# Transposed projections: accumulation layout of the high/low split products in PSUM and their evacuation

A Trainium2 kernel in Tile, reviewed for correctness before it was run.

## The reference

~~~python
import jax, jax.numpy as jnp
from jax import lax
import numpy as np
D_MODEL = 2048
BATCH = 1
SEQ = 256
DEPTH = 1
MEM_LEN = 256
HEAD_DIM = 128
MOBA_HEADS = 8
MOBA_W = MOBA_HEADS * HEAD_DIM
MOBA_BLOCK = 256
MOBA_TOPK = 3
MOBA_Q_CHUNK = 64
GMLP_GROUPS = 4
GMLP_W = GMLP_GROUPS * HEAD_DIM
GMLP_CHUNK = 128
MEM_HEADS = 4
MEM_W = MEM_HEADS * HEAD_DIM
D_MIX = MOBA_W + GMLP_W + MEM_W
IN_SPLITS = (MOBA_W, MOBA_W, MOBA_W, MOBA_W, GMLP_W, GMLP_W, GMLP_W, MEM_W, MEM_W)
D_IN = sum(IN_SPLITS)
IN_SPLIT_POINTS = tuple(int(c) for c in np.cumsum(IN_SPLITS)[:-1])
ROPE_THETA = 10000.0
LN_EPS = 1e-5
DEEPNORM_ALPHA = (2.0 * DEPTH) ** 0.25
DEEPNORM_BETA = (8.0 * DEPTH) ** -0.25
NEG_INF = -1e30
kernel_name = "hymba_moba_gmlp_memxattn_deepnorm"
def layer_norm(x, g, b):
    xf = x.astype(jnp.float32)
    mu = xf.mean(-1, keepdims=True)
    var = jnp.square(xf - mu).mean(-1, keepdims=True)
    return ((xf - mu) * lax.rsqrt(var + LN_EPS) * g.astype(jnp.float32) + b.astype(jnp.float32)).astype(x.dtype)
def rope(x, positions):
    half = HEAD_DIM // 2
    inv_freq = ROPE_THETA ** (-jnp.arange(half, dtype=jnp.float32) / half)
    ang = positions.astype(jnp.float32)[..., None] * inv_freq
    cos = jnp.cos(ang)[:, :, None, :]
    sin = jnp.sin(ang)[:, :, None, :]
    xf = x.astype(jnp.float32)
    x1, x2 = xf[..., :half], xf[..., half:]
    return jnp.concatenate([x1 * cos - x2 * sin, x2 * cos + x1 * sin], axis=-1).astype(x.dtype)
def moba_attention(q, k, v):
    b, s, h, d = q.shape
    s_pad = -(-s // MOBA_BLOCK) * MOBA_BLOCK
    pad = ((0, 0), (0, s_pad - s), (0, 0), (0, 0))
    q, k, v = (jnp.pad(t, pad).transpose(0, 2, 1, 3) for t in (q, k, v))
    nb = s_pad // MOBA_BLOCK
    n_sel = min(MOBA_TOPK, nb)
    kb = k.reshape(b, h, nb, MOBA_BLOCK, d)
    vb = v.reshape(b, h, nb, MOBA_BLOCK, d)
    k_mean = kb.astype(jnp.float32).mean(axis=3)
    q_block = jnp.arange(s_pad) // MOBA_BLOCK
    gate = jnp.einsum('bhsd,bhnd->bhsn', q.astype(jnp.float32), k_mean)
    past = jnp.arange(nb)[None, :] < q_block[:, None]
    gate = jnp.where(past, gate, NEG_INF)
    _, sel_idx = lax.top_k(gate, n_sel)
    sel_valid = sel_idx < q_block[:, None]
    scale = d ** -0.5
    bi = jnp.arange(b)[:, None, None, None]
    hi = jnp.arange(h)[None, :, None, None]
    key_off = jnp.arange(MOBA_BLOCK)
    q_off = jnp.arange(MOBA_Q_CHUNK)
    n_keys_sel = n_sel * MOBA_BLOCK
    def chunk(c):
        start = c * MOBA_Q_CHUNK
        q_c = lax.dynamic_slice_in_dim(q, start, MOBA_Q_CHUNK, axis=2)
        idx_c = lax.dynamic_slice_in_dim(sel_idx, start, MOBA_Q_CHUNK, axis=2)
        val_c = lax.dynamic_slice_in_dim(sel_valid, start, MOBA_Q_CHUNK, axis=2)
        blk = start // MOBA_BLOCK
        k_own = lax.dynamic_index_in_dim(kb, blk, axis=2, keepdims=False)
        v_own = lax.dynamic_index_in_dim(vb, blk, axis=2, keepdims=False)
        k_sel = kb[bi, hi, idx_c]
        v_sel = vb[bi, hi, idx_c]
        l_sel = jnp.einsum('bhqd,bhqnkd->bhqnk', q_c, k_sel).astype(jnp.float32) * scale
        l_sel = jnp.where(val_c[..., None], l_sel, NEG_INF).reshape(b, h, MOBA_Q_CHUNK, n_keys_sel)
        l_own = jnp.einsum('bhqd,bhkd->bhqk', q_c, k_own).astype(jnp.float32) * scale
        causal = (blk * MOBA_BLOCK + key_off)[None, :] <= (start + q_off)[:, None]
        l_own = jnp.where(causal, l_own, NEG_INF)
        p = jax.nn.softmax(jnp.concatenate([l_sel, l_own], axis=-1), axis=-1).astype(v.dtype)
        p_sel = p[..., :n_keys_sel].reshape(b, h, MOBA_Q_CHUNK, n_sel, MOBA_BLOCK)
        p_own = p[..., n_keys_sel:]
        return (jnp.einsum('bhqnk,bhqnkd->bhqd', p_sel, v_sel)
                + jnp.einsum('bhqk,bhkd->bhqd', p_own, v_own))
    out = lax.map(chunk, jnp.arange(s_pad // MOBA_Q_CHUNK))
    out = out.transpose(1, 0, 3, 2, 4).reshape(b, s_pad, h, d)
    return out[:, :s]
def gmlp_spatial_gate(u, v, ln_g, ln_b, w_s, b_s):
    u = jax.nn.gelu(u)
    v = layer_norm(jax.nn.gelu(v), ln_g, ln_b)
    b, s, _ = v.shape
    v = v.reshape(b, s // GMLP_CHUNK, GMLP_CHUNK, GMLP_GROUPS, HEAD_DIM)
    tril = jnp.tril(jnp.ones((GMLP_CHUNK, GMLP_CHUNK), dtype=bool))
    w = jnp.where(tril, w_s, 0)
    mixed = jnp.einsum('gts,bnsgc->bntgc', w, v) + b_s.T[None, None, :, :, None]
    return u * mixed.reshape(b, s, GMLP_W)
def memory_attention(q, mem_k, mem_v):
    logits = jnp.einsum('bshd,bmhd->bhsm', q, mem_k).astype(jnp.float32) * (HEAD_DIM ** -0.5)
    p = jax.nn.softmax(logits, axis=-1).astype(mem_v.dtype)
    return jnp.einsum('bhsm,bmhd->bshd', p, mem_v)
def setup_inputs(seed: int = 0) -> dict:
    key = jax.random.key(seed)
    ks = jax.random.split(key, 12)
    f32 = jnp.float32
    x = jax.random.normal(ks[0], (BATCH, SEQ, D_MODEL), f32)
    mem = jax.random.normal(ks[1], (BATCH, MEM_LEN, D_MODEL), f32)
    positions = jnp.broadcast_to(jnp.arange(SEQ, dtype=jnp.int32), (BATCH, SEQ))
    w_in = jax.random.normal(ks[2], (DEPTH, D_MODEL, D_IN), f32) * D_MODEL ** -0.5
    w_mem_kv = jax.random.normal(ks[3], (DEPTH, D_MODEL, 2 * MEM_W), f32) * D_MODEL ** -0.5
    gmlp_ln_g = 1.0 + 0.02 * jax.random.normal(ks[4], (DEPTH, GMLP_W), f32)
    gmlp_ln_b = 0.02 * jax.random.normal(ks[5], (DEPTH, GMLP_W), f32)
    gmlp_w_s = jax.random.normal(ks[6], (DEPTH, GMLP_GROUPS, GMLP_CHUNK, GMLP_CHUNK), f32) * GMLP_CHUNK ** -0.5
    gmlp_b_s = 1.0 + 0.1 * jax.random.normal(ks[7], (DEPTH, GMLP_GROUPS, GMLP_CHUNK), f32)
    w_out = jax.random.normal(ks[8], (DEPTH, D_MIX, D_MODEL), f32) * (D_MIX ** -0.5) * DEEPNORM_BETA
    ln_g = 1.0 + 0.02 * jax.random.normal(ks[9], (DEPTH, D_MODEL), f32)
    ln_b = 0.02 * jax.random.normal(ks[10], (DEPTH, D_MODEL), f32)
    return {"x": x, "mem": mem, "positions": positions, "w_in": w_in, "w_mem_kv": w_mem_kv,
            "gmlp_ln_g": gmlp_ln_g, "gmlp_ln_b": gmlp_ln_b, "gmlp_w_s": gmlp_w_s,
            "gmlp_b_s": gmlp_b_s, "w_out": w_out, "ln_g": ln_g, "ln_b": ln_b}
def reference(x, mem, positions, w_in, w_mem_kv, gmlp_ln_g, gmlp_ln_b, gmlp_w_s, gmlp_b_s,
              w_out, ln_g, ln_b):
    b, s, _ = x.shape
    for l in range(DEPTH):
        proj = jnp.einsum('bsd,de->bse', x, w_in[l])
        q_mo, k_mo, v_mo, g_mo, u_gm, v_gm, g_gm, q_me, g_me = jnp.split(proj, IN_SPLIT_POINTS, axis=-1)
        q_mo = rope(q_mo.reshape(b, s, MOBA_HEADS, HEAD_DIM), positions)
        k_mo = rope(k_mo.reshape(b, s, MOBA_HEADS, HEAD_DIM), positions)
        v_mo = v_mo.reshape(b, s, MOBA_HEADS, HEAD_DIM)
        y_mo = moba_attention(q_mo, k_mo, v_mo).reshape(b, s, MOBA_W) * jax.nn.silu(g_mo)
        y_gm = gmlp_spatial_gate(u_gm, v_gm, gmlp_ln_g[l], gmlp_ln_b[l], gmlp_w_s[l], gmlp_b_s[l]) * jax.nn.silu(g_gm)
        mem_k, mem_v = jnp.split(jnp.einsum('bmd,de->bme', mem, w_mem_kv[l]), 2, axis=-1)
        y_me = memory_attention(q_me.reshape(b, s, MEM_HEADS, HEAD_DIM),
                                mem_k.reshape(b, MEM_LEN, MEM_HEADS, HEAD_DIM),
                                mem_v.reshape(b, MEM_LEN, MEM_HEADS, HEAD_DIM)).reshape(b, s, MEM_W) * jax.nn.silu(g_me)
        y = jnp.concatenate([y_mo, y_gm, y_me], axis=-1)
        sub = jnp.einsum('bse,ed->bsd', y, w_out[l])
        x = layer_norm(DEEPNORM_ALPHA * x + sub, ln_g[l], ln_b[l])
    return x
_first_inputs = setup_inputs
def setup_inputs(seed=0):
    import zlib
    import numpy as np
    out = dict(_first_inputs(seed))
    spreads = {}
    factors = {'mem': 3.779,
     'w_mem_kv': 3.753,
     'gmlp_ln_g': 8.0,
     'gmlp_ln_b': 8.0,
     'gmlp_b_s': 5.847,
     'ln_g': 2.789,
     'ln_b': 2.86}
    for name, (base, spread) in spreads.items():
        noise = np.random.default_rng([zlib.crc32(name.encode()), seed]).standard_normal(out[name].shape)
        drawn = base * np.exp(spread * noise) if base else spread * noise
        out[name] = __import__('jax').numpy.asarray(drawn.astype(out[name].dtype))
    for name, factor in factors.items():
        out[name] = (out[name] * factor).astype(out[name].dtype)
    return out
_narrow_inputs = setup_inputs
def setup_inputs(seed=0):
    out = dict(_narrow_inputs(seed))
    wider = {'gmlp_ln_g': 12.0, 'gmlp_ln_b': 12.0, 'ln_g': 3.13, 'ln_b': 3.14}
    for name, times in wider.items():
        mean = out[name].mean()
        out[name] = (mean + times * (out[name] - mean)).astype(out[name].dtype)
    return out
_drawn_inputs = setup_inputs
def setup_inputs(seed=0):
    import zlib
    import numpy as np
    out = dict(_drawn_inputs(seed))
    spreads = {}
    factors = {}
    for name, (base, spread) in spreads.items():
        noise = np.random.default_rng([zlib.crc32(name.encode()), seed]).standard_normal(out[name].shape)
        drawn = base * np.exp(spread * noise) if base else spread * noise
        out[name] = __import__('jax').numpy.asarray(drawn.astype(out[name].dtype))
    for name, factor in factors.items():
        out[name] = (out[name] * factor).astype(out[name].dtype)
    return out
~~~

## The kernel before

This version passed the check below.

~~~python
import math
from contextlib import ExitStack
import concourse.bass as bass
import concourse.tile as tile
from concourse import mybir
from concourse.masks import make_identity
from concourse._compat import with_exitstack
F32 = mybir.dt.float32
F32R = mybir.dt.float32r
I32 = mybir.dt.int32
BF16 = mybir.dt.bfloat16
AF = mybir.ActivationFunctionType
ALU = mybir.AluOpType
AX = mybir.AxisListType
P = 128
S = 256
D = 2048
KT = D // P
NT = S // P
HD = 128
NW = 512
ROPE_THETA = 10000.0
LN_EPS = 1e-5
ALPHA = 2.0 ** 0.25
SCALE = HD ** -0.5
NEG = -1e30
GELU_C = math.sqrt(2.0 / math.pi)
GELU_A = 0.044715
MAGIC = 1.5 * 2.0 ** 23
PI_F = 3.1415925
Q_MO, K_MO, V_MO, G_MO, U_GM, V_GM, G_GM, Q_ME, G_ME = 0, 8, 16, 24, 32, 36, 40, 44, 48
STREAM = [("N", "mem", 4 * P, NW)] + [("T", "mem", b) for b in range(4)]
STREAM += [("T", "in", Q_ME + b) for b in range(4)] + [("T", "in", G_ME + b) for b in range(4)]
for _g in range(2):
    STREAM.append(("N", "in", (V_MO + 4 * _g) * P, NW))
    for _h in range(4 * _g, 4 * _g + 4):
        STREAM += [("T", "in", K_MO + _h), ("T", "in", Q_MO + _h), ("T", "in", G_MO + _h)]
STREAM.append(("N", "in", V_GM * P, NW))
STREAM += [("T", "in", U_GM + b) for b in range(4)] + [("T", "in", G_GM + b) for b in range(4)]
OUT_ORDER = [0, 1, 2, 3, 4, 5, 6, 7, 12, 13, 14, 15, 8, 9, 10, 11]
OUT_COLS = [(0, 512), (512, 512), (1024, 512), (1536, 256), (1792, 256)]
STREAM += [("N", "out", c, w) for c, w in OUT_COLS]
FINISH = [(0, 512), (512, 512), (1024, 512), (1536, 256), (1792, 256)]
PIECE = 1024
LEAD = 3
N_WARM = 7
def pieces_of(item):
    width = P if item[0] == "T" else item[3]
    kts = PIECE // width
    return KT // kts, kts, width
def _two_pi_parts():
    parts, rest = [], 2.0 * math.pi
    for bits in (9, 9, 9, 9):
        ulp = 2.0 ** (math.floor(math.log2(rest)) - bits + 1)
        c = math.floor(rest / ulp) * ulp
        parts.append(c)
        rest -= c
    parts.append(rest)
    return parts
@with_exitstack
def hymba_layer(ctx: ExitStack, tc: tile.TileContext, xT, memT, x, pos, inv_freq, w, wsT, b_s,
                gln_g, gln_b, ln_g, ln_b, out):
    nc = tc.nc
    def pool(name, bufs, space=None):
        kw = {"space": space} if space is not None else {}
        return ctx.enter_context(tc.tile_pool(name=name, bufs=bufs, **kw))
    const = pool("const", 1)
    big = pool("big", 1)
    wp = pool("wp", 1)
    act = pool("act", 2)
    work = pool("work", 2)
    ps_acc = pool("ps_acc", 4, bass.MemoryType.PSUM)
    ps_side = pool("ps_side", 4, bass.MemoryType.PSUM)
    def f32(ap):
        return ap.bitcast(F32)
    def bcast(v, n):
        return bass.AP(tensor=v.tensor, offset=v.offset, ap=[[0, P], [1, n]])
    def split(hi, lo, src):
        nc.scalar.activation(hi, src, AF.Copy)
        nc.vector.tensor_tensor(out=lo, in0=src, in1=f32(hi), op=ALU.subtract)
    def mm3(o, a, b, start, stop):
        nc.tensor.matmul(o, a[0], b[0], start=start, stop=False)
        nc.tensor.matmul(o, a[0], b[1], start=False, stop=False)
        nc.tensor.matmul(o, a[1], b[0], start=False, stop=stop)
    zero = const.tile([P, NW], BF16, name="zero")
    nc.vector.memset(zero, 0.0)
    idle = ps_side.tile([P, NW], F32, tag="side", name="idle")
    for _ in range(N_WARM):
        nc.tensor.matmul(idle, zero[:, :P], zero, start=True, stop=True)
    pieces = []
    for i, item in enumerate(STREAM):
        n, kts, width = pieces_of(item)
        for j in range(n):
            pieces.append((i, j, kts, width))
    first_piece = {}
    for n, (i, j, _, _) in enumerate(pieces):
        if j == 0:
            first_piece[i] = n
    ready, first = {}, {}
    def load_piece(n):
        if n >= len(pieces) or n in ready:
            return
        i, j, kts, width = pieces[n]
        raw = wp.tile([P, kts, width], F32, tag="wraw", name="wraw", bufs=6)
        hi = wp.tile([P, kts, width], F32R, tag="whi", name="whi", bufs=LEAD + 1)
        lo = wp.tile([P, kts, width], F32R, tag="wlo", name="wlo", bufs=LEAD + 1)
        src = w[n].rearrange("p (k n) -> p k n", k=kts)
        if n == 0:
            a = wp.tile([P, S], F32, tag="araw", name="araw0", bufs=3)
            nc.sync.dma_start(a, memT[:, 0, :])
            for c in range(0, width, S):
                nc.sync.dma_start(raw[:, 0, c:c + S], src[:, 0, c:c + S])
            first.update(a=a, w=raw[:, 0, :])
            load_act(memT, memX, 1, 1)
            nc.sync.dma_start(raw[:, 1, :], src[:, 1, :])
            split(hi[:, 1, :], lo[:, 1, :], raw[:, 1, :])
        else:
            nc.sync.dma_start(raw, src)
            split(hi, lo, raw)
        if n == 1:
            split(memX[:, 0, 0, :], memX[:, 0, 1, :], first["a"])
        if 0 < n < first_piece[1]:
            load_act(memT, memX, kts * n, kts)
        ready[n] = (hi, lo)
    memX = big.tile([P, KT, 2, S], F32R, tag="mem", name="memX")
    xX = big.tile([P, KT, 2, S], F32R, tag="x", name="xX")
    def load_act(src, dst, k0, n):
        raw = wp.tile([P, 2, S], F32, tag="araw", name="araw", bufs=3)
        nc.sync.dma_start(raw[:, :n, :], src[:, k0:k0 + n, :])
        split(dst[:, k0:k0 + n, 0, :], dst[:, k0:k0 + n, 1, :], raw[:, :n, :])
    slots, clock = {}, [0]
    def after(n, fn):
        slots.setdefault(clock[0] + n, []).append(fn)
    def pump():
        for fn in slots.pop(clock[0], []):
            fn()
        clock[0] += 1
    item = [0]
    def next_pieces(hook=None):
        i = item[0]
        item[0] += 1
        n, kts, width = pieces_of(STREAM[i])
        for j in range(n):
            for m in range(LEAD + 1):
                load_piece(first_piece[i] + j + m)
            if hook is not None:
                hook(j)
            yield j, kts, ready.pop(first_piece[i] + j)
    def proj_t(X, hook=None):
        assert STREAM[item[0]][0] == "T"
        acc = ps_acc.tile([P, 2, S], F32, tag="acc", name="acc")
        flat = acc.rearrange("p a s -> p (a s)")
        for j, kts, (hi, lo) in next_pieces(hook):
            for m in range(kts):
                k = j * kts + m
                nc.tensor.matmul(flat, hi[:, m, :], X[:, k].rearrange("p a s -> p (a s)"), start=k == 0, stop=False)
                nc.tensor.matmul(acc[:, 0, :], lo[:, m, :], X[:, k, 0, :], start=False, stop=k == KT - 1)
                if m % 4 == 3:
                    pump()
        part = work.tile([P, S], F32, tag="part", name="part")
        nc.scalar.activation(part, acc[:, 1, :], AF.Copy)
        r = work.tile([P, S], F32, tag="projT", name="projT")
        nc.vector.tensor_tensor(out=r, in0=acc[:, 0, :], in1=part, op=ALU.add)
        return r
    def proj_n(X, order=range(KT), hook=None, apart=False):
        assert STREAM[item[0]][0] == "N"
        width = STREAM[item[0]][3]
        acc = [ps_acc.tile([P, width], F32, tag="acc", name="acc") for _ in range(NT)]
        def tile_of(t, j, kts, hi, lo):
            for m in range(kts):
                k = order[j * kts + m]
                tk = slice(t * P, (t + 1) * P)
                mm3(acc[t], (X[:, k, 0, tk], X[:, k, 1, tk]), (hi[:, m, :], lo[:, m, :]),
                    j + m == 0, j * kts + m == KT - 1)
        held = []
        for j, kts, (hi, lo) in next_pieces(hook):
            held.append((j, kts, hi, lo))
            if apart:
                tile_of(0, j, kts, hi, lo)
                continue
            for m in range(kts):
                k = order[j * kts + m]
                if X is memX and k == 0:
                    for c in range(0, width, S):
                        for t in range(NT):
                            nc.tensor.matmul(acc[t][:, c:c + S], first["a"][:, t * P:(t + 1) * P],
                                             first["w"][:, c:c + S], start=c == 0, stop=False)
                    continue
                for t in range(NT):
                    tk = slice(t * P, (t + 1) * P)
                    mm3(acc[t], (X[:, k, 0, tk], X[:, k, 1, tk]), (hi[:, m, :], lo[:, m, :]),
                        j + m == 0, j * kts + m == KT - 1)
                pump()
        if apart:
            yield acc[0]
            for h in held:
                tile_of(1, *h)
            yield acc[1]
        else:
            yield from acc
    ident = const.tile([P, P], F32, name="ident")
    make_identity(nc, ident)
    causal = const.tile([P, 3, P], F32, name="causal")
    nc.gpsimd.memset(causal, 0.0)
    for b in (0, 2):
        nc.gpsimd.affine_select(out=causal[:, b, :], in_=causal[:, b, :], compare_op=ALU.is_ge, fill=NEG / SCALE,
                                base=0, pattern=[[-1, P]], channel_multiplier=1)
    cosT = const.tile([P, S], F32, name="cosT")
    sinT = const.tile([P, S], F32, name="sinT")
    def rotary():
        posi = work.tile([P, S], I32, tag="y", name="posi")
        nc.sync.dma_start(posi, bcast(pos, S))
        invf = const.tile([P, 1], F32, name="invf")
        nc.sync.dma_start(invf, inv_freq)
        a = work.tile([P, S], F32, tag="ropes", name="ang")
        m = work.tile([P, S], F32, tag="part", name="angm")
        n = work.tile([P, S], F32, tag="part", name="angn")
        r = work.tile([P, S], F32, tag="projT", name="angr")
        c = _two_pi_parts()
        big_c = [v * 2.0 ** 14 for v in c]
        def less(dst, src, mult, const_):
            nc.vector.scalar_tensor_tensor(out=dst, in0=mult, scalar=-const_, in1=src, op0=ALU.mult, op1=ALU.add)
        def near(dst, src, per):
            nc.vector.tensor_scalar(out=dst, in0=src, scalar1=1.0 / per, scalar2=MAGIC, op0=ALU.mult, op1=ALU.add)
            nc.vector.tensor_scalar(out=dst, in0=dst, scalar1=-MAGIC, scalar2=None, op0=ALU.add)
        nc.vector.tensor_copy(a, posi)
        nc.vector.tensor_scalar(out=a, in0=a, scalar1=invf, scalar2=None, op0=ALU.mult)
        near(m, a, 2.0 * math.pi * 2.0 ** 14)
        less(a, a, m, big_c[0])
        less(a, a, m, big_c[1])
        less(r, a, m, big_c[2])
        near(n, r, 2.0 * math.pi)
        less(a, a, n, c[0])
        less(a, a, m, big_c[2])
        less(a, a, n, c[1])
        less(a, a, m, big_c[3])
        less(a, a, n, c[2])
        less(a, a, m, big_c[4])
        less(a, a, n, c[3])
        less(a, a, n, c[4])
        nc.vector.tensor_scalar(out=a, in0=a, scalar1=PI_F, scalar2=-PI_F, op0=ALU.min, op1=ALU.max)
        nc.scalar.activation(sinT, a, AF.Sin)
        nc.scalar.activation(r, a, AF.Sin, scale=0.5)
        nc.vector.tensor_tensor(out=r, in0=r, in1=r, op=ALU.mult)
        nc.vector.tensor_scalar(out=cosT, in0=r, scalar1=-2.0, scalar2=1.0, op0=ALU.mult, op1=ALU.add)
        nc.vector.tensor_scalar(out=sinT[P // 2:], in0=sinT[P // 2:], scalar1=-1.0, scalar2=None, op0=ALU.mult)
    def split_pair(src, tag, hi=0):
        t = act.tile([P, 2, S], F32R, tag=tag, name=tag, bufs=4)
        split(t[:, hi, :], t[:, 1 - hi, :], src)
        return t
    def rope(q):
        half = P // 2
        sw = work.tile([P, S], F32, tag="ropes", name="ropes")
        nc.vector.tensor_tensor(out=sw[:half], in0=q[half:], in1=sinT[half:], op=ALU.mult)
        nc.vector.tensor_tensor(out=sw[half:], in0=q[:half], in1=sinT[:half], op=ALU.mult)
        nc.vector.tensor_tensor(out=q, in0=q, in1=cosT, op=ALU.mult)
        nc.vector.tensor_tensor(out=q, in0=q, in1=sw, op=ALU.add)
        return q
    def silu2(g, tag, bufs=2):
        th = work.tile([P, S], F32, tag="ropes", name="th")
        nc.scalar.activation(th, g, AF.Tanh, scale=0.5)
        o = act.tile([P, S], F32, tag=tag, name=tag, bufs=bufs)
        nc.vector.scalar_tensor_tensor(out=o, in0=th, scalar=1.0, in1=g, op0=ALU.add, op1=ALU.mult)
        return o
    def gelu2(g, width, out_):
        sq = work.tile([P, width], F32, tag="gl", name="gl")
        nc.scalar.activation(sq, g, AF.Square)
        nc.vector.tensor_scalar(out=sq, in0=sq, scalar1=GELU_A, scalar2=1.0, op0=ALU.mult, op1=ALU.add)
        nc.vector.tensor_tensor(out=sq, in0=sq, in1=g, op=ALU.mult)
        nc.scalar.activation(sq, sq, AF.Tanh, scale=GELU_C)
        nc.vector.scalar_tensor_tensor(out=out_, in0=sq, scalar=1.0, in1=g, op0=ALU.add, op1=ALU.mult)
        return out_
    def rsqrt(dst, var, eps):
        e = work.tile([P, 2], F32, tag="rsq", name="rsq")
        nc.vector.memset(e[:, 1:2], -0.5)
        nc.vector.tensor_scalar(out=e[:, 0:1], in0=var, scalar1=eps, scalar2=None, op0=ALU.add)
        nc.gpsimd.tensor_tensor(out=dst, in0=e[:, 0:1], in1=e[:, 1:2], op=ALU.pow)
    def values(acc, tag):
        r = []
        for t in range(NT):
            v = act.tile([P, 2, NW], F32R, tag=tag, name=tag, bufs=2)
            split(v[:, 0, :], v[:, 1, :], acc[t])
            r.append(v)
        return r
    def attention(q, k, v, h, gate, et, is_causal):
        wide = [P, 2 * P] if is_causal else [2 * P, 2 * P]
        at = [0, wide[0]]
        total = sum(wide)
        hd = slice(h * P, (h + 1) * P)
        st = {}
        def scores():
            sc = ps_side.tile([P, 2 * S], F32, tag="side", name="sc")
            kl, kh = k[:, 0, :], k[:, 1, :]
            for t in range(NT):
                qh, ql = (q[:, i, t * P:(t + 1) * P] for i in range(2))
                if is_causal and t == 0:
                    nc.tensor.matmul(sc[:, :S].rearrange("p (a b) -> p a b", a=2), qh, k[:, :, :P], start=True, stop=False)
                    nc.tensor.matmul(sc[:, P:S], ql, kh[:, :P], start=False, stop=True)
                else:
                    mm3(sc[:, t * S:(t + 1) * S], (qh, ql), (kh, kl), True, True)
            if is_causal:
                src = work.tile([P, total], F32, tag="gl", name="ms")
                nc.vector.tensor_tensor(out=src, in0=sc[:, P:], in1=causal.rearrange("p a b -> p (a b)"), op=ALU.add)
                nc.vector.tensor_tensor(out=src[:, :P], in0=sc[:, :P], in1=src[:, :P], op=ALU.add)
            else:
                src = sc
            stat = work.tile([P, 3, NT], F32, tag="stat", name="stat")
            p = work.tile([P, total // P, P], F32, tag="p", name="p")
            pf = p.rearrange("p a b -> p (a b)")
            for t in range(NT):
                nc.vector.reduce_max(stat[:, 0, t:t + 1], src[:, at[t]:at[t] + wide[t]], axis=AX.X)
            nc.vector.tensor_scalar(out=stat[:, 0, :], in0=stat[:, 0, :], scalar1=-SCALE, scalar2=None, op0=ALU.mult)
            for t in range(NT):
                ts_ = slice(at[t], at[t] + wide[t])
                nc.scalar.activation(pf[:, ts_], src[:, ts_], AF.Exp, bias=stat[:, 0, t:t + 1], scale=SCALE,
                                     accum_out=stat[:, 1, t:t + 1])
            nc.vector.reciprocal(stat[:, 2, :], stat[:, 1, :])
            for t in range(NT):
                ts_ = slice(at[t], at[t] + wide[t])
                nc.vector.tensor_scalar(out=pf[:, ts_], in0=pf[:, ts_], scalar1=stat[:, 2, t:t + 1], scalar2=0.5,
                                        op0=ALU.mult, op1=ALU.mult)
            st["p"] = p
        def turn():
            tp = ps_side.tile([P, total // P, P], F32, tag="side", name="ptp")
            blocks = [(0, 0), (1, 0), (1, 1)] if is_causal else [(0, 0), (1, 0), (0, 1), (1, 1)]
            for n, (t, b) in enumerate(blocks):
                nc.tensor.transpose(tp[:, n, :], st["p"][:, at[t] // P + b, :], ident)
            pT = work.tile([P, 2, 2 * S], F32R, tag="pT", name="pT")
            split(pT[:, 0, :total], pT[:, 1, :total], tp.rearrange("p a b -> p (a b)"))
            st["pT"] = pT
        def weigh():
            pv = ps_side.tile([P, 2 * S], F32, tag="side", name="pv")
            pT = st["pT"]
            y = work.tile([P, S], F32, tag="y", name="y")
            vh, vl = ([v[b][:, i, hd] for b in range(NT)] for i in range(2))
            if is_causal:
                last = slice(S, S + P)
                mm3(pv[:, :S], (vh[0], vl[0]), (pT[:, 0, :S], pT[:, 1, :S]), True, True)
                nc.tensor.matmul(pv[:, S:].rearrange("p (a b) -> p a b", a=2), vh[1], pT[:, :, last], start=True, stop=False)
                nc.tensor.matmul(pv[:, S:S + P], vl[1], pT[:, 0, last], start=False, stop=True)
                part = work.tile([P, P], F32, tag="part", name="pvp")
                nc.vector.reduce_sum(part, pv[:, P:].rearrange("p (a b) -> p b a", a=3), axis=AX.X)
                nc.vector.tensor_tensor(out=y[:, :P], in0=pv[:, :P], in1=gate[h][:, :P], op=ALU.mult)
                nc.vector.tensor_tensor(out=y[:, P:], in0=part, in1=gate[h][:, P:], op=ALU.mult)
            else:
                for b in range(NT):
                    src = slice(b * S, (b + 1) * S)
                    mm3(pv[:, :S], (vh[b], vl[b]), (pT[:, 0, src], pT[:, 1, src]), b == 0, b == NT - 1)
                nc.vector.tensor_tensor(out=y, in0=pv[:, :S], in1=gate[h], op=ALU.mult)
            split(yX[0][:, et, 0, :], yX[0][:, et, 1, :], y)
        after(6, scores)
        after(11, turn)
        after(14, weigh)
    yX = [None]
    mv = values(list(proj_n(memX)), "mv")
    mk = []
    for h in range(4):
        def hook(j, h=h):
            load_act(xT, xX, 4 * h + 2 * j, 2)
            if h == 0 and j == 0:
                rotary()
        mk.append(split_pair(proj_t(memX, hook), "mk", 1))
    qme = [split_pair(proj_t(xX), "qme") for _ in range(4)]
    yX[0] = big.tile([P, KT, 2, S], F32R, tag="mem", name="yX")
    gme = {}
    for h in range(4):
        attention(qme[h], mk[h], mv, h, gme, 12 + h, False)
        gme[h] = silu2(proj_t(xX), "gme", 4)
    late = {}
    def load_late():
        ws = act.tile([P, 4, P], F32, tag="vg", name="ws")
        nc.sync.dma_start(ws, wsT)
        for g in range(4):
            nc.gpsimd.affine_select(out=ws[:, g, :], in_=ws[:, g, :], compare_op=ALU.is_ge, fill=0.0,
                                    base=0, pattern=[[1, P]], channel_multiplier=-1)
        wsx = act.tile([P, 2, 4, P], F32R, tag="wsx", name="wsx", bufs=1)
        split(wsx[:, 0], wsx[:, 1], ws)
        bs = act.tile([P, 4, P], F32, tag="bs", name="bs", bufs=1)
        nc.sync.dma_start(bs, bass.AP(tensor=b_s.tensor, offset=b_s.offset, ap=[[0, P], [P, 4], [1, P]]))
        gg = act.tile([P, NW], F32, tag="gg", name="gg", bufs=1)
        nc.sync.dma_start(gg, bcast(gln_g, NW))
        gb = act.tile([P, NW], F32, tag="gb", name="gb", bufs=1)
        nc.sync.dma_start(gb, bcast(gln_b, NW))
        late.update(ws=wsx, bs=bs, gg=gg, gb=gb)
    for grp in range(2):
        v = values(list(proj_n(xX)), "v")
        for h in range(4):
            k = split_pair(rope(proj_t(xX)), "mk", 1)
            q = split_pair(rope(proj_t(xX)), "qme")
            gate = {}
            attention(q, k, v, h, gate, 4 * grp + h, True)
            gate[h] = silu2(proj_t(xX), "gmo")
        if grp == 0:
            load_late()
    vl = []
    for acc in proj_n(xX):
        g = gelu2(acc, NW, act.tile([P, NW], F32, tag="vg", name="vg", bufs=2))
        st = work.tile([P, 6], F32, tag="bn", name="bn")
        nc.vector.bn_stats(st, g)
        mvr = work.tile([P, 2], F32, tag="mvr", name="mvr")
        nc.vector.bn_aggr(mvr, st)
        rs = work.tile([P, 1], F32, tag="rs", name="rs")
        rsqrt(rs, mvr[:, 1:2], 4.0 * LN_EPS)
        nc.vector.scalar_tensor_tensor(out=g, in0=g, scalar=mvr[:, 0:1], in1=late["gg"], op0=ALU.subtract, op1=ALU.mult)
        nc.vector.scalar_tensor_tensor(out=g, in0=g, scalar=rs, in1=late["gb"], op0=ALU.mult, op1=ALU.add)
        vx = act.tile([P, 2, NW], F32R, tag="mv", name="vx")
        split(vx[:, 0, :], vx[:, 1, :], g)
        vl.append(vx)
    um = {}
    def mix(g):
        gs = slice(g * P, (g + 1) * P)
        pm = ps_side.tile([P, NT, 2, P], F32, tag="side", name="pm")
        w2 = late["ws"][:, :, g, :]
        for t in range(NT):
            nc.tensor.matmul(pm[:, t], vl[t][:, 0, gs], w2, start=True, stop=False)
            nc.tensor.matmul(pm[:, t, 0, :], vl[t][:, 1, gs], w2[:, 0, :], start=False, stop=True)
        o = um[g].rearrange("p (t n) -> p t n", t=NT)
        mixed = work.tile([P, NT, P], F32, tag="gl", name="mixed")
        nc.vector.tensor_tensor(out=mixed, in0=pm[:, :, 0, :], in1=late["bs"][:, g:g + 1, :].to_broadcast([P, NT, P]),
                                op=ALU.add)
        nc.vector.tensor_tensor(out=mixed, in0=pm[:, :, 1, :], in1=mixed, op=ALU.add)
        nc.vector.tensor_tensor(out=o, in0=o, in1=mixed, op=ALU.mult)
    for g in range(4):
        um[g] = gelu2(proj_t(xX), S, act.tile([P, S], F32, tag="gme", name="um", bufs=4))
        after(8 + g, lambda g=g: mix(g))
    for g in range(4):
        gate = silu2(proj_t(xX), "gmo")
        y = work.tile([P, S], F32, tag="y", name="ygm")
        nc.vector.scalar_tensor_tensor(out=y, in0=um[g], scalar=0.25, in1=gate, op0=ALU.mult, op1=ALU.mult)
        split(yX[0][:, 8 + g, 0, :], yX[0][:, 8 + g, 1, :], y)
    xs, lg, lb = {}, {}, {}
    def load_x(n):
        c, wd = OUT_COLS[n]
        for t in range(NT):
            xs[t, n] = act.tile([P, wd], F32, tag="v", name="xs", bufs=2)
            nc.sync.dma_start(xs[t, n], x[t, :, c:c + wd])
    def load_ln():
        for n in range(4):
            for lst, src, tag in ((lg, ln_g, "mk"), (lb, ln_b, "qme")):
                lst[n] = act.tile([P, NW], F32, tag=tag, name="lnp", bufs=4)
                nc.sync.dma_start(lst[n], bcast(src[n * NW:(n + 1) * NW], NW))
    hX = big.tile([P, NT, D], F32, tag="x", name="hX")
    bn = [act.tile([P, len(OUT_COLS), 6], F32, tag=f"obn{t}", name=f"obn{t}", bufs=1) for t in range(NT)]
    def finish(t):
        mvr = work.tile([P, 2], F32, tag="mvr", name="omv")
        nc.vector.bn_aggr(mvr, bn[t].rearrange("p a b -> p (a b)"))
        rs = work.tile([P, 1], F32, tag="rs", name="ors")
        rsqrt(rs, mvr[:, 1:2], LN_EPS)
        nm = work.tile([P, 1], F32, tag="nm", name="nm")
        neg = work.tile([P, 1], F32, tag="neg", name="neg")
        nc.vector.tensor_scalar(out=neg, in0=mvr[:, 0:1], scalar1=-1.0, scalar2=None, op0=ALU.mult)
        nc.gpsimd.tensor_tensor(out=nm, in0=neg, in1=rs, op=ALU.mult)
        for c, wd in FINISH:
            cs, ls = slice(c, c + wd), slice(c % NW, c % NW + wd)
            o, g, b = hX[:, t, cs], lg[c // NW][:, ls], lb[c // NW][:, ls]
            if c == 0:
                nc.scalar.activation(o, o, AF.Identity, scale=rs, bias=nm)
                nc.gpsimd.tensor_tensor(out=o, in0=o, in1=g, op=ALU.mult)
                nc.gpsimd.tensor_tensor(out=o, in0=o, in1=b, op=ALU.add)
            else:
                nc.vector.scalar_tensor_tensor(out=o, in0=o, scalar=mvr[:, 0:1], in1=g, op0=ALU.subtract, op1=ALU.mult)
                nc.vector.scalar_tensor_tensor(out=o, in0=o, scalar=rs, in1=b, op0=ALU.mult, op1=ALU.add)
            if c:
                nc.sync.dma_start(out[t, :, cs], o)
        cs = slice(0, FINISH[0][1])
        nc.scalar.dma_start(out[t, :, cs], hX[:, t, cs])
    for n, (c, wd) in enumerate(OUT_COLS):
        last = n == len(OUT_COLS) - 1
        def hook(j, n=n):
            if j == 0:
                load_x(n)
                if n == 1:
                    load_ln()
        for t, acc in enumerate(proj_n(yX[0], OUT_ORDER, hook, apart=last)):
            cs = slice(c, c + wd)
            nc.vector.scalar_tensor_tensor(out=hX[:, t, cs], in0=xs[t, n], scalar=ALPHA, in1=acc,
                                           op0=ALU.mult, op1=ALU.add)
            nc.vector.bn_stats(bn[t][:, n, :], hX[:, t, cs])
            if last:
                finish(t)
def kernel(x, mem, positions, w_in, w_mem_kv, gmlp_ln_g, gmlp_ln_b, gmlp_w_s, gmlp_b_s, w_out, ln_g, ln_b):
    import numpy as np
    import concourse.bacc as bacc
    from concourse.bass_utils import run_bass_kernel_spmd
    def stationary(a):
        return a[0].T.reshape(KT, P, S).transpose(1, 0, 2)
    mats = {"mem": w_mem_kv[0], "in": w_in[0], "out": w_out[0][np.concatenate([np.arange(P) + P * e for e in OUT_ORDER])]}
    stream = []
    for item in STREAM:
        n, kts, width = pieces_of(item)
        c = item[2] * P if item[0] == "T" else item[2]
        stream.append(mats[item[1]][:, c:c + width].reshape(n, kts, P, width).transpose(0, 2, 1, 3).reshape(n, P, PIECE))
    inv_freq = (ROPE_THETA ** (-np.arange(64, dtype=np.float64) / 64)).astype(np.float32)
    ins = {
        "xT": stationary(x),
        "memT": stationary(mem),
        "xrow": x[0].reshape(NT, P, D),
        "pos": positions[0],
        "inv_freq": np.concatenate([inv_freq, inv_freq])[:, None],
        "weights": np.concatenate(stream),
        "wsT": gmlp_w_s[0].transpose(2, 0, 1),
        "b_s": gmlp_b_s[0],
        "gln_g": gmlp_ln_g[0],
        "gln_b": gmlp_ln_b[0],
        "ln_gv": ln_g[0],
        "ln_bv": ln_b[0],
    }
    nc = bacc.Bacc("TRN2", target_bir_lowering=False, num_devices=1)
    arrays, args = {}, []
    for name, a in ins.items():
        a = np.ascontiguousarray(a)
        arrays[name] = a
        args.append(nc.dram_tensor(name, a.shape, mybir.dt.from_np(a.dtype), kind="ExternalInput").ap())
    o = nc.dram_tensor("out", (NT, P, D), F32, kind="ExternalOutput").ap()
    with tile.TileContext(nc) as tc:
        hymba_layer(tc, *args, o)
    r = run_bass_kernel_spmd(nc, [arrays], core_ids=[0])
    return r.results[0]["out"].reshape(1, S, D)
~~~

## The change

Each transposed projection sums three products of split operands: high·high, high·low and low·high. The change collects all three in one 256-column half of the accumulator. The wide high-weight matmul gets an output pattern that visits that half twice, once for each half of the moving operand. The low-weight matmul now opens the group, and evacuation becomes a single ScalarE copy in place of a copy followed by a VectorE add.

~~~diff
--- before.py
+++ after.py
@@ -152,16 +152,15 @@
         flat = acc.rearrange("p a s -> p (a s)")
         for j, kts, (hi, lo) in next_pieces(hook):
             for m in range(kts):
                 k = j * kts + m
-                nc.tensor.matmul(flat, hi[:, m, :], X[:, k].rearrange("p a s -> p (a s)"), start=k == 0, stop=False)
-                nc.tensor.matmul(acc[:, 0, :], lo[:, m, :], X[:, k, 0, :], start=False, stop=k == KT - 1)
+                nc.tensor.matmul(acc[:, 0, :], lo[:, m, :], X[:, k, 0, :], start=k == 0, stop=False)
+                twice = acc[:, 0:1, :].to_broadcast([P, 2, S])
+                nc.tensor.matmul(twice, hi[:, m, :], X[:, k], start=False, stop=k == KT - 1)
                 if m % 4 == 3:
                     pump()
-        part = work.tile([P, S], F32, tag="part", name="part")
-        nc.scalar.activation(part, acc[:, 1, :], AF.Copy)
         r = work.tile([P, S], F32, tag="projT", name="projT")
-        nc.vector.tensor_tensor(out=r, in0=acc[:, 0, :], in1=part, op=ALU.add)
+        nc.scalar.activation(r, acc[:, 0, :], AF.Copy)
         return r
     def proj_n(X, order=range(KT), hook=None, apart=False):
         assert STREAM[item[0]][0] == "N"
         width = STREAM[item[0]][3]
~~~

## The check

The check is the build for the chip, then a run in the instruction-level simulator with its race detector on. The run must end, and the outputs must be finite and agree with the reference within bounds. The ways it can end:

A. it passes
B. a data race: two accesses to the same memory (SBUF, PSUM or DRAM) that nothing orders, a PSUM bank conflict among them
C. a semaphore race: a wait that different increments can meet, or an increment or clear that is not ordered with a wait and can change what the wait sees
D. deadlock or hang: instructions wait on each other for ever, whether the build finds the cycle, the simulator stops, or the run times out
E. NaN or inf turns up in an output or on the way
F. wrong values: finite, but they differ from the reference by more than the check allows
G. a read of memory that was never written or still holds another tile's data, or an access out of bounds
H. the build refuses the kernel: no space, an operand or instruction that the hardware rules do not allow, or a check of the builder such as low-precision accumulation
I. the chip stops the program with an error

## The review, before the run

**Least trusted place: the output pattern of the wide matmul.** `twice = acc[:, 0:1, :].to_broadcast([P, 2, S])` has free dimensions of step 0, count 2 and step 1, count 256. One instruction produces 512 output columns for 256 distinct fp32 words. Columns n and n+256 share an address.

The intended result per k-tile is acc += hi·Xhi + hi·Xlo. That holds only if the second visit reads what the first visit stored.

The Trainium skill's page "PSUM — Partial Sum Buffer" gives the rule: with flags 0, a matmul adds where the written bit is set and overwrites where it is clear. It gives no measurement of a matmul that names an element twice. No line of the kernel that passed depends on that either. The only earlier `to_broadcast`, on `late["bs"]`, is an input.

An instruction-level simulator may form the whole product, read the destination view, add, and store the view. Both copies then start from the same old value, and the later copy is the one kept:
- The opener at k=0 gives acc = lo·Xhi.
- The wide matmul stores old + hi·Xhi, then old + hi·Xlo at the same address.
- After 16 k-tiles, acc = Σ(lo·Xhi + hi·Xlo). The dominant Σ hi·Xhi is gone, leaving only the split residues.

Every `proj_t` result would then be close to zero, including all G_MO, G_GM and G_ME gates. `silu2` computes (tanh(g/2)+1)·g, which also goes to about zero, so each gated branch vanishes. The output falls to roughly layer_norm(ALPHA·x). That is finite but far from the reference. Softmax over tiny scores is finite, so NaN is not expected. If the simulator accumulates column by column in stream order, the sum is right and the change passes.

**Builder.** Shapes agree: output [P, 2, S], moving `X[:, k]` [P, 2, S], stationary [P, P]. N is 512, within one bank. Three-dimensional matmul outputs were already accepted in `scores` (`rearrange("p (a b) -> p a b", a=2)`). A rule against a zero step on a written operand is possible, but the pages state none for matmul.

**Written bits.** The opener has `start=k == 0` on `acc[:, 0, :]`, so it clears the bank and sets the bits of columns 0–255. All later writes go to those columns with `start=False`. Putting the narrow matmul first is sound, because it keeps `start` off the doubled pattern. `stop` has moved to the last wide matmul, which is the last issued.

**Uninitialised reads.** `acc[:, 1, :]` is no longer written. It is also no longer read, since evacuation reads only `acc[:, 0, :]`. The tile still reserves the full bank, which is harmless.

**PSUM slots and ordering.** `acc` uses 4 buffers as before. `ps_acc` and `ps_side` together hold 4 + 4 = 8 banks. Writers are TensorE in program order. The ScalarE copy depends on the final matmul through the tile's history, and slot reuse waits for that copy. The zero-step pattern covers the same bytes as `acc[:, 0, :]`, so overlap tracking should catch it.

**SBUF slots.** `projT` stays at two buffers, with the ScalarE copy as its writer. `rope` updates it in place on VectorE, and `split_pair`, `silu2` and `gelu2` consume it. `part` loses one user; `angm`, `angn` and `pvp` remain. No wait cycle is added.

**Semaphores.** None are written by hand. The `pump()` calls and the `after` offsets are unchanged.

**Numerics if the accumulation is sequential.** The same three products are summed in fp32 in a different order. That is harmless.

**Race detection.** The duplicate writes sit inside one instruction, so no pair of instructions is left unordered.

Every other suspicion closes on a line of code. The repeated destination does not.

Chances: A 27%, B 2%, C 1%, D 1%, E 1%, F 52%, G 2%, H 13%, I 1%.

Forecast: F.

## The result

The version was refused by the build.

~~~text
AssertionError: Matmult output 0 (acc_309): the access pattern [[512, 128], [0, 2], [1, 256]] ([step, count] pairs, steps in elements) names some elements more than once. No semaphore wait can go between two writes of one instruction, and bass does not define which of them stays (an accumulating DMA loses additions). Name each element once, or split the instruction into several, each waiting for the one before to complete.
  line 515, in kernel: hymba_layer(tc, *args, o)
  line 361, in hymba_layer: mk.append(split_pair(proj_t(memX, hook), "mk", 1))
  line 158, in proj_t: nc.tensor.matmul(twice, hi[:, m, :], X[:, k], start=False, stop=k == KT - 1)
~~~

## The repair

A later version passed the same check. Against the failing version:

~~~diff
--- before.py
+++ after.py
@@ -29,7 +29,7 @@
 MAGIC = 1.5 * 2.0 ** 23
 PI_F = 3.1415925
 Q_MO, K_MO, V_MO, G_MO, U_GM, V_GM, G_GM, Q_ME, G_ME = 0, 8, 16, 24, 32, 36, 40, 44, 48
-STREAM = [("N", "mem", 4 * P, NW)] + [("T", "mem", b) for b in range(4)]
+STREAM = [("H", "mem", 4 * P, NW)] + [("T", "mem", b) for b in range(4)]
 STREAM += [("T", "in", Q_ME + b) for b in range(4)] + [("T", "in", G_ME + b) for b in range(4)]
 for _g in range(2):
     STREAM.append(("N", "in", (V_MO + 4 * _g) * P, NW))
@@ -41,10 +41,13 @@
 OUT_COLS = [(0, 512), (512, 512), (1024, 512), (1536, 256), (1792, 256)]
 STREAM += [("N", "out", c, w) for c, w in OUT_COLS]
 FINISH = [(0, 512), (512, 512), (1024, 512), (1536, 256), (1792, 256)]
+AHEAD = 2
 PIECE = 1024
 LEAD = 3
 N_WARM = 7
 def pieces_of(item):
+    if item[0] == "H":
+        return KT, 1, item[3]
     width = P if item[0] == "T" else item[3]
     kts = PIECE // width
     return KT // kts, kts, width
@@ -58,7 +61,7 @@
     parts.append(rest)
     return parts
 @with_exitstack
-def hymba_layer(ctx: ExitStack, tc: tile.TileContext, xT, memT, x, pos, inv_freq, w, wsT, b_s,
+def hymba_layer(ctx: ExitStack, tc: tile.TileContext, xT, head, x, pos, inv_freq, w, wsT, b_s,
                 gln_g, gln_b, ln_g, ln_b, out):
     nc = tc.nc
     def pool(name, bufs, space=None):
@@ -80,8 +83,8 @@
         nc.vector.tensor_tensor(out=lo, in0=src, in1=f32(hi), op=ALU.subtract)
     def mm3(o, a, b, start, stop):
         nc.tensor.matmul(o, a[0], b[0], start=start, stop=False)
-        nc.tensor.matmul(o, a[0], b[1], start=False, stop=False)
-        nc.tensor.matmul(o, a[1], b[0], start=False, stop=stop)
+        nc.tensor.matmul(o, a[1], b[0], start=False, stop=False)
+        nc.tensor.matmul(o, a[0], b[1], start=False, stop=stop)
     zero = const.tile([P, NW], BF16, name="zero")
     nc.vector.memset(zero, 0.0)
     idle = ps_side.tile([P, NW], F32, tag="side", name="idle")
@@ -96,31 +99,26 @@
     for n, (i, j, _, _) in enumerate(pieces):
         if j == 0:
             first_piece[i] = n
-    ready, first = {}, {}
+    ready = {}
     def load_piece(n):
         if n >= len(pieces) or n in ready:
             return
         i, j, kts, width = pieces[n]
-        raw = wp.tile([P, kts, width], F32, tag="wraw", name="wraw", bufs=6)
         hi = wp.tile([P, kts, width], F32R, tag="whi", name="whi", bufs=LEAD + 1)
         lo = wp.tile([P, kts, width], F32R, tag="wlo", name="wlo", bufs=LEAD + 1)
-        src = w[n].rearrange("p (k n) -> p k n", k=kts)
-        if n == 0:
-            a = wp.tile([P, S], F32, tag="araw", name="araw0", bufs=3)
-            nc.sync.dma_start(a, memT[:, 0, :])
-            for c in range(0, width, S):
-                nc.sync.dma_start(raw[:, 0, c:c + S], src[:, 0, c:c + S])
-            first.update(a=a, w=raw[:, 0, :])
-            load_act(memT, memX, 1, 1)
-            nc.sync.dma_start(raw[:, 1, :], src[:, 1, :])
-            split(hi[:, 1, :], lo[:, 1, :], raw[:, 1, :])
+        if STREAM[i][0] == "H":
+            both = wp.tile([P, PIECE], F32, tag="wraw", name="hraw", bufs=6)[:, :S + width]
+            nc.sync.dma_start(both, head[j])
+            if j == 0:
+                nc.vector.tensor_copy(memX[:, j, 0, :], both[:, :S])
+            else:
+                nc.scalar.activation(memX[:, j, 0, :], both[:, :S], AF.Copy)
+            nc.vector.tensor_tensor(out=memX[:, j, 1, :], in0=both[:, :S], in1=f32(memX[:, j, 0, :]), op=ALU.subtract)
+            split(hi[:, 0, :], lo[:, 0, :], both[:, S:])
         else:
-            nc.sync.dma_start(raw, src)
+            raw = wp.tile([P, kts, width], F32, tag="wraw", name="wraw", bufs=6)
+            nc.sync.dma_start(raw, w[n - KT].rearrange("p (k n) -> p k n", k=kts))
             split(hi, lo, raw)
-        if n == 1:
-            split(memX[:, 0, 0, :], memX[:, 0, 1, :], first["a"])
-        if 0 < n < first_piece[1]:
-            load_act(memT, memX, kts * n, kts)
         ready[n] = (hi, lo)
     memX = big.tile([P, KT, 2, S], F32R, tag="mem", name="memX")
     xX = big.tile([P, KT, 2, S], F32R, tag="x", name="xX")
@@ -153,16 +151,17 @@
         for j, kts, (hi, lo) in next_pieces(hook):
             for m in range(kts):
                 k = j * kts + m
-                nc.tensor.matmul(acc[:, 0, :], lo[:, m, :], X[:, k, 0, :], start=k == 0, stop=False)
-                twice = acc[:, 0:1, :].to_broadcast([P, 2, S])
-                nc.tensor.matmul(twice, hi[:, m, :], X[:, k], start=False, stop=k == KT - 1)
+                nc.tensor.matmul(flat, hi[:, m, :], X[:, k].rearrange("p a s -> p (a s)"), start=k == 0, stop=False)
+                nc.tensor.matmul(acc[:, 0, :], lo[:, m, :], X[:, k, 0, :], start=False, stop=k == KT - 1)
                 if m % 4 == 3:
                     pump()
+        part = work.tile([P, S], F32, tag="part", name="part")
+        nc.scalar.activation(part, acc[:, 1, :], AF.Copy)
         r = work.tile([P, S], F32, tag="projT", name="projT")
-        nc.scalar.activation(r, acc[:, 0, :], AF.Copy)
+        nc.vector.tensor_tensor(out=r, in0=acc[:, 0, :], in1=part, op=ALU.add)
         return r
     def proj_n(X, order=range(KT), hook=None, apart=False):
-        assert STREAM[item[0]][0] == "N"
+        assert STREAM[item[0]][0] in "HN"
         width = STREAM[item[0]][3]
         acc = [ps_acc.tile([P, width], F32, tag="acc", name="acc") for _ in range(NT)]
         def tile_of(t, j, kts, hi, lo):
@@ -179,16 +178,16 @@
                 continue
             for m in range(kts):
                 k = order[j * kts + m]
-                if X is memX and k == 0:
-                    for c in range(0, width, S):
+                tk = [slice(t * P, (t + 1) * P) for t in range(NT)]
+                if X is memX:
+                    for a, b in ((0, hi), (1, hi), (0, lo)):
                         for t in range(NT):
-                            nc.tensor.matmul(acc[t][:, c:c + S], first["a"][:, t * P:(t + 1) * P],
-                                             first["w"][:, c:c + S], start=c == 0, stop=False)
-                    continue
-                for t in range(NT):
-                    tk = slice(t * P, (t + 1) * P)
-                    mm3(acc[t], (X[:, k, 0, tk], X[:, k, 1, tk]), (hi[:, m, :], lo[:, m, :]),
-                        j + m == 0, j * kts + m == KT - 1)
+                            nc.tensor.matmul(acc[t], X[:, k, a, tk[t]], b[:, m, :], start=k == 0 and a == 0 and b is hi,
+                                             stop=k == KT - 1 and b is lo)
+                else:
+                    for t in range(NT):
+                        mm3(acc[t], (X[:, k, 0, tk[t]], X[:, k, 1, tk[t]]), (hi[:, m, :], lo[:, m, :]),
+                            j + m == 0, j * kts + m == KT - 1)
                 pump()
         if apart:
             yield acc[0]
@@ -445,24 +444,19 @@
         nc.vector.bn_aggr(mvr, bn[t].rearrange("p a b -> p (a b)"))
         rs = work.tile([P, 1], F32, tag="rs", name="ors")
         rsqrt(rs, mvr[:, 1:2], LN_EPS)
-        nm = work.tile([P, 1], F32, tag="nm", name="nm")
-        neg = work.tile([P, 1], F32, tag="neg", name="neg")
-        nc.vector.tensor_scalar(out=neg, in0=mvr[:, 0:1], scalar1=-1.0, scalar2=None, op0=ALU.mult)
-        nc.gpsimd.tensor_tensor(out=nm, in0=neg, in1=rs, op=ALU.mult)
-        for c, wd in FINISH:
-            cs, ls = slice(c, c + wd), slice(c % NW, c % NW + wd)
-            o, g, b = hX[:, t, cs], lg[c // NW][:, ls], lb[c // NW][:, ls]
-            if c == 0:
-                nc.scalar.activation(o, o, AF.Identity, scale=rs, bias=nm)
-                nc.gpsimd.tensor_tensor(out=o, in0=o, in1=g, op=ALU.mult)
-                nc.gpsimd.tensor_tensor(out=o, in0=o, in1=b, op=ALU.add)
-            else:
-                nc.vector.scalar_tensor_tensor(out=o, in0=o, scalar=mvr[:, 0:1], in1=g, op0=ALU.subtract, op1=ALU.mult)
-                nc.vector.scalar_tensor_tensor(out=o, in0=o, scalar=rs, in1=b, op0=ALU.mult, op1=ALU.add)
-            if c:
-                nc.sync.dma_start(out[t, :, cs], o)
-        cs = slice(0, FINISH[0][1])
-        nc.scalar.dma_start(out[t, :, cs], hX[:, t, cs])
+        def part(c, wd):
+            return hX[:, t, c:c + wd], lg[c // NW][:, c % NW:c % NW + wd], lb[c // NW][:, c % NW:c % NW + wd]
+        def centre(c, wd):
+            o, g, _ = part(c, wd)
+            nc.vector.scalar_tensor_tensor(out=o, in0=o, scalar=mvr[:, 0:1], in1=g, op0=ALU.subtract, op1=ALU.mult)
+        for c, wd in FINISH[:AHEAD]:
+            centre(c, wd)
+        for n, (c, wd) in enumerate(FINISH):
+            if n >= AHEAD:
+                centre(c, wd)
+            o, _, b = part(c, wd)
+            nc.vector.scalar_tensor_tensor(out=o, in0=o, scalar=rs, in1=b, op0=ALU.mult, op1=ALU.add)
+            (nc.sync if n % 2 else nc.scalar).dma_start(out[t, :, c:c + wd], o)
     for n, (c, wd) in enumerate(OUT_COLS):
         last = n == len(OUT_COLS) - 1
         def hook(j, n=n):
@@ -485,14 +479,16 @@
         return a[0].T.reshape(KT, P, S).transpose(1, 0, 2)
     mats = {"mem": w_mem_kv[0], "in": w_in[0], "out": w_out[0][np.concatenate([np.arange(P) + P * e for e in OUT_ORDER])]}
     stream = []
-    for item in STREAM:
+    memT, c = stationary(mem), STREAM[0][2]
+    head = np.concatenate([memT.transpose(1, 0, 2), mats["mem"][:, c:c + NW].reshape(KT, P, NW)], axis=2)
+    for item in STREAM[1:]:
         n, kts, width = pieces_of(item)
         c = item[2] * P if item[0] == "T" else item[2]
         stream.append(mats[item[1]][:, c:c + width].reshape(n, kts, P, width).transpose(0, 2, 1, 3).reshape(n, P, PIECE))
     inv_freq = (ROPE_THETA ** (-np.arange(64, dtype=np.float64) / 64)).astype(np.float32)
     ins = {
         "xT": stationary(x),
-        "memT": stationary(mem),
+        "head": head,
         "xrow": x[0].reshape(NT, P, D),
         "pos": positions[0],
         "inv_freq": np.concatenate([inv_freq, inv_freq])[:, None],
~~~

## Which parts matter

Each of these was run through the same check:

- only the part of the repair at lines 32 to 44 (from `STREAM = [("N", "mem", 4 * P, NW)] + [("T", "mem", b) for b in range(4`) of the failing version: was refused by the build ("AssertionError:  /   line 516, in kernel: hymba_layer(tc, *args, o) /   line 355, in hymba_layer: mv = values(list(proj_n(memX)), "mv")")
- only the part of the repair at lines 488 to 495 (from `for item in STREAM:`) of the failing version: was refused by the build ("AssertionError: in_.size() = 12288, out.size() = 32768 in_.shape = (16, 768), out.shape = (128, 256) /   line 354, in hymba_layer: mv = values(list(proj_n(memX)), "mv") /   line 175, in proj_n: for j, kts, (hi, lo) in next_pieces(hook):")
- the repair without its part at lines 83 to 99 (from `nc.tensor.matmul(o, a[0], b[1], start=False, stop=False)`) of the failing version: passed the check
- the repair without its part at lines 488 to 495 (from `for item in STREAM:`) of the failing version: was refused by the build ("ValueError: cannot reshape array of size 1048576 into shape (16,128,1024) /   line 485, in kernel: stream.append(mats[item[1]][:, c:c + width].reshape(n, kts, P, width).transpose(0, 2, 1, 3).reshape(n, P, PIECE))")

## Why

**The fault.** Two lines in `proj_t` make it:

- `twice = acc[:, 0:1, :].to_broadcast([P, 2, S])`
- `nc.tensor.matmul(twice, hi[:, m, :], X[:, k], start=False, stop=k == KT - 1)`

`acc` is a `[P, 2, S]` F32 tile, so one row holds 2 × 256 = 512 elements. The slice `acc[:, 0:1, :]` keeps the first 256 of them. `to_broadcast` stretches the middle dimension to count 2 with step 0.

The result is the pattern in the message, `[[512, 128], [0, 2], [1, 256]]`. Per partition it names 2 × 256 = 512 places, but only 256 are distinct. Column n of the high half and column n of the low half of `X[:, k]` both go to element n of `acc[:, 0, :]`.

**How the message comes about.** The builder inspects the output pattern when the matmul is created and raises there. It gives two reasons: no semaphore wait can go between two writes of one instruction, and `bass does not define which of them stays`.

The traceback ends at line 158, reached from `mk.append(split_pair(proj_t(memX, hook), "mk", 1))`. That is the first place in code order where `proj_t` is called. The pattern does not depend on `h`, `j`, `m` or `k`, so the first wide matmul built is the one refused: `h` = 0, `k` = 0. The narrow matmul is built just before it and drew no complaint. Nothing was simulated.

**What removes it.** The repair's lines in `proj_t` restore the wide matmul onto `flat`, with `start=k == 0`. `flat` covers all 512 elements of `acc` and names each once. The high product lands in `acc[:, 0, :]` and the low-order product in `acc[:, 1, :]`.

The narrow matmul again adds into `acc[:, 0, :]`. The two halves are joined after accumulation: ScalarE copies `acc[:, 1, :]` into `part`, and VectorE adds `acc[:, 0, :]` to it. Going through `part` leaves that add only one PSUM input.

This is a cure and not a silencing of the check. The addition of the two products now takes place in a separate instruction with a defined order. The saved add is given up.

**What decides it.** The change touched only `proj_t`. Putting back those lines alone gives the kernel before the change, and that version passed the check.

The runs of parts do not test the fault:

- The part at lines 32 to 44 alone was refused at the line that calls `proj_n(memX)` for `mv`. That call comes before any `proj_t`. The empty assertion fits `assert STREAM[item[0]][0] == "N"` meeting the new `"H"` item.
- The part at lines 488 to 495 alone was refused in the same early call, on a size mismatch of 12288 against 32768.
- The repair without lines 488 to 495 failed while `kernel` reshaped the stream on the host.
- The repair without lines 83 to 99 passed, so that part is not needed.

The `"H"` stream item, the `head` array, the new load path and the rewritten `finish` have nothing to do with the refusal.

**What is not settled.** The evidence does not show what sums the simulator would have formed had the build let the pattern through (not run).

## On a chip

Nothing shown settles what a chip would do with a matmul output that names an element twice: the Trainium skill's page "PSUM — Partial Sum Buffer" gives the accumulate rule but no measurement of this case. The losses measured on the page "DMA: Bandwidth & Descriptors" are for DMA destinations, and the tool message says that bass does not define which of the two writes stays.

## The review in hindsight

The review named the right place and the right property: "One instruction produces 512 output columns for 256 distinct fp32 words." It then chose F at 52% and gave H 13%.

The sentence "A rule against a zero step on a written operand is possible, but the pages state none for matmul" is true; what went wrong is the weight drawn from it. Silence about matmul was taken as likely acceptance. Apart from that sentence, the builder paragraph tested shape agreement, N = 512 within one bank and the number of dimensions.

Two things pointed to the build. The review had found the meaning of the instruction to hang on an unstated visiting order, and the repeat is plain in the static steps and counts, so a builder can see it without running anything. The DMA page also already tells authors to name each destination element once, while allowing a source to repeat. The review noted that the only earlier `to_broadcast` was an input, but did not draw that read-against-write distinction for the build.

The arithmetic for F, with Σ hi·Xhi lost, rests on an assumed simulator that was never reached. The findings on written bits and on the unread `acc[:, 1, :]` were not contradicted.

## What to carry to other kernels

When a change puts a broadcast or any zero-step view on the output side of an instruction, multiply the counts of its pattern and compare with the number of distinct elements. If an element is named twice, expect the build to refuse it, even for an accumulating matmul into PSUM. A source may repeat, as `late["bs"]` does here, but a destination should name each element once. Add the parts with a second instruction that is ordered after the first.
